# A change to a kernel

A Trainium2 kernel in Tile. Each change is traced through the code before it is run; then its result is given, and at the end why.

## The reference

~~~python
import jax, jax.numpy as jnp
from jax import lax
import numpy as np
D_MODEL = 1024
BATCH = 1
SEQ = 1024
DEPTH = 2
N_MIXERS = 2
NORM_EPS = 1e-5
DILATED_GROUPS = ((128, 1), (512, 4), (2048, 16))
N_GROUPS = len(DILATED_GROUPS)
ATTN_HEADS = 8
HEAD_DIM = D_MODEL // ATTN_HEADS
ATTN_WIDTH = ATTN_HEADS * HEAD_DIM
ATTN_IN = N_GROUPS * 3 * ATTN_WIDTH
ATTN_BLOCK = 128
ROPE_THETA = 10000.0
GLA_HEADS = 4
GLA_KEY_DIM = D_MODEL // 2
GLA_VAL_DIM = D_MODEL
GLA_DK = GLA_KEY_DIM // GLA_HEADS
GLA_DV = GLA_VAL_DIM // GLA_HEADS
GLA_GATE_RANK = 16
GLA_GATE_NORMALIZER = 16.0
GLA_CHUNK = 64
GLA_IN = 2 * GLA_KEY_DIM + 2 * GLA_VAL_DIM + GLA_GATE_RANK
D_FF = 4 * D_MODEL
kernel_name = "hybrid_dilated_attn_gla_sqrelu"
def rmsnorm(x, w):
    xf = x.astype(jnp.float32)
    y = xf * lax.rsqrt(jnp.mean(xf * xf, axis=-1, keepdims=True) + NORM_EPS)
    return (y * w.astype(jnp.float32)).astype(x.dtype)
def rope_tables(seq_len, dim):
    pos = jnp.arange(seq_len, dtype=jnp.float32)
    inv_freq = ROPE_THETA ** (-jnp.arange(0, dim, 2, dtype=jnp.float32) / dim)
    ang = pos[:, None] * inv_freq[None, :]
    return jnp.cos(ang), jnp.sin(ang)
def apply_rope(t, cos, sin):
    tf = t.astype(jnp.float32)
    half = tf.shape[-1] // 2
    t1, t2 = tf[..., :half], tf[..., half:]
    c = cos[None, :, None, :]
    s = sin[None, :, None, :]
    return jnp.concatenate([t1 * c - t2 * s, t2 * c + t1 * s], axis=-1)
def dilated_group_attention(q, k, v, dil, n_back):
    B, S, H, D = q.shape
    L = S // dil
    def to_res(t):
        return t.reshape(B, L, dil, H, D).transpose(0, 2, 3, 1, 4)
    C = min(ATTN_BLOCK, L)
    nb = -(-L // C)
    Lp = nb * C
    K = n_back + C
    qr = jnp.pad(to_res(q), ((0, 0), (0, 0), (0, 0), (0, Lp - L), (0, 0)))
    qr = qr.reshape(B, dil, H, nb, C, D)
    kv_pad = ((0, 0), (0, 0), (0, 0), (n_back, Lp - L), (0, 0))
    kr = jnp.pad(to_res(k), kv_pad)
    vr = jnp.pad(to_res(v), kv_pad)
    idx = jnp.arange(nb)[:, None] * C + jnp.arange(K)[None, :]
    kb = kr[:, :, :, idx, :]
    vb = vr[:, :, :, idx, :]
    s = jnp.einsum('bzhnqd,bzhnkd->bzhnqk', qr, kb)
    qi = jnp.arange(C)[:, None]
    kj = jnp.arange(K)[None, :]
    rel = qi - kj + n_back
    key_idx = jnp.arange(nb)[:, None, None] * C + kj[None] - n_back
    mask = (rel >= 0) & (rel <= n_back) & (key_idx >= 0)
    s = jnp.where(mask, s, -jnp.inf)
    m = jnp.max(s, axis=-1, keepdims=True)
    p = jnp.exp(s - m)
    l = jnp.sum(p, axis=-1)
    o = jnp.einsum('bzhnqk,bzhnkd->bzhnqd', p, vb) / l[..., None]
    lse = m[..., 0] + jnp.log(l)
    o = o.reshape(B, dil, H, Lp, D)[:, :, :, :L]
    o = o.transpose(0, 3, 1, 2, 4).reshape(B, S, H, D)
    lse = lse.reshape(B, dil, H, Lp)[:, :, :, :L]
    lse = lse.transpose(0, 3, 1, 2).reshape(B, S, H)
    return o, lse
def dilated_attention(h, w_in, w_out):
    B, S, _ = h.shape
    qkv = (h @ w_in).reshape(B, S, N_GROUPS, 3, ATTN_HEADS, HEAD_DIM)
    cos, sin = rope_tables(S, HEAD_DIM)
    outs, lses = [], []
    for g, (window, dil) in enumerate(DILATED_GROUPS):
        q = apply_rope(qkv[:, :, g, 0], cos, sin) * (HEAD_DIM ** -0.5)
        k = apply_rope(qkv[:, :, g, 1], cos, sin)
        v = qkv[:, :, g, 2].astype(jnp.float32)
        o_g, lse_g = dilated_group_attention(q, k, v, dil, window // dil)
        outs.append(o_g)
        lses.append(lse_g)
    alpha = jax.nn.softmax(jnp.stack(lses, axis=0), axis=0)
    o = jnp.sum(alpha[..., None] * jnp.stack(outs, axis=0), axis=0)
    return o.reshape(B, S, ATTN_WIDTH).astype(h.dtype) @ w_out
def gla_mixer(h, w_in, w_gate_up, b_gate, norm_w, w_out):
    B, S, _ = h.shape
    nc = S // GLA_CHUNK
    proj = h @ w_in
    s1 = GLA_KEY_DIM
    s2 = 2 * GLA_KEY_DIM
    s3 = s2 + GLA_VAL_DIM
    s4 = s3 + GLA_VAL_DIM
    q, k, v = proj[..., :s1], proj[..., s1:s2], proj[..., s2:s3]
    g_out, gate_lr = proj[..., s3:s4], proj[..., s4:]
    gk = gate_lr @ w_gate_up + b_gate
    log_a = jax.nn.log_sigmoid(gk.astype(jnp.float32)) / GLA_GATE_NORMALIZER
    def chunked(t, d):
        t = t.astype(jnp.float32).reshape(B, nc, GLA_CHUNK, GLA_HEADS, d)
        return t.transpose(0, 3, 1, 2, 4)
    qc = chunked(q, GLA_DK) * (GLA_DK ** -0.5)
    kc = chunked(k, GLA_DK)
    vc = chunked(v, GLA_DV)
    b = jnp.cumsum(chunked(log_a, GLA_DK), axis=-2)
    b_last = b[..., -1:, :]
    q_t = qc * jnp.exp(b)
    k_t = kc * jnp.exp(-b)
    causal = jnp.tril(jnp.ones((GLA_CHUNK, GLA_CHUNK), dtype=bool))
    A = jnp.where(causal, jnp.einsum('bhncd,bhnsd->bhncs', q_t, k_t), 0.0)
    o_intra = jnp.einsum('bhncs,bhnsv->bhncv', A, vc)
    U = jnp.einsum('bhncd,bhncv->bhndv', kc * jnp.exp(b_last - b), vc)
    decay = jnp.exp(b_last[..., 0, :])
    def step(state, inp):
        u, a = inp
        return a[..., None] * state + u, state
    init = jnp.zeros((B, GLA_HEADS, GLA_DK, GLA_DV), jnp.float32)
    _, s_prev = lax.scan(step, init, (jnp.moveaxis(U, 2, 0), jnp.moveaxis(decay, 2, 0)))
    s_prev = jnp.moveaxis(s_prev, 0, 2)
    o = o_intra + jnp.einsum('bhncd,bhndv->bhncv', q_t, s_prev)
    o = o.transpose(0, 2, 3, 1, 4).reshape(B, S, GLA_HEADS, GLA_DV)
    o = rmsnorm(o, norm_w)
    gate = jax.nn.silu(g_out.astype(jnp.float32)).reshape(B, S, GLA_HEADS, GLA_DV)
    o = (o * gate).reshape(B, S, GLA_VAL_DIM).astype(h.dtype)
    return o @ w_out
def sq_relu_mlp(h, w_up, w_down):
    a = jax.nn.relu(h @ w_up)
    return (a * a) @ w_down
def setup_inputs(seed: int = 0) -> dict:
    key = jax.random.key(seed)
    ks = jax.random.split(key, 16)
    n_attn = (DEPTH + 1) // N_MIXERS
    n_gla = DEPTH // N_MIXERS
    def w(k, shape, fan_in):
        return jax.random.normal(k, shape, jnp.float32) * (fan_in ** -0.5)
    def gain(k, shape):
        return 1.0 + 0.02 * jax.random.normal(k, shape, jnp.float32)
    return {
        "x": jax.random.normal(ks[0], (BATCH, SEQ, D_MODEL), jnp.float32),
        "norm_mix_w": gain(ks[1], (DEPTH, D_MODEL)),
        "norm_mlp_w": gain(ks[2], (DEPTH, D_MODEL)),
        "final_norm_w": gain(ks[3], (D_MODEL,)),
        "attn_w_in": w(ks[4], (n_attn, D_MODEL, ATTN_IN), D_MODEL),
        "attn_w_out": w(ks[5], (n_attn, ATTN_WIDTH, D_MODEL), ATTN_WIDTH),
        "gla_w_in": w(ks[6], (n_gla, D_MODEL, GLA_IN), D_MODEL),
        "gla_w_gate_up": w(ks[7], (n_gla, GLA_GATE_RANK, GLA_KEY_DIM), GLA_GATE_RANK),
        "gla_b_gate": 0.02 * jax.random.normal(ks[8], (n_gla, GLA_KEY_DIM), jnp.float32),
        "gla_norm_w": gain(ks[9], (n_gla, GLA_DV)),
        "gla_w_out": w(ks[10], (n_gla, GLA_VAL_DIM, D_MODEL), GLA_VAL_DIM),
        "mlp_w_up": w(ks[11], (DEPTH, D_MODEL, D_FF), D_MODEL),
        "mlp_w_down": w(ks[12], (DEPTH, D_FF, D_MODEL), D_FF),
    }
def reference(x, norm_mix_w, norm_mlp_w, final_norm_w, attn_w_in, attn_w_out,
              gla_w_in, gla_w_gate_up, gla_b_gate, gla_norm_w, gla_w_out,
              mlp_w_up, mlp_w_down):
    for i in range(DEPTH):
        h = rmsnorm(x, norm_mix_w[i])
        j = i // N_MIXERS
        if i % N_MIXERS == 0:
            x = x + dilated_attention(h, attn_w_in[j], attn_w_out[j])
        else:
            x = x + gla_mixer(h, gla_w_in[j], gla_w_gate_up[j], gla_b_gate[j],
                              gla_norm_w[j], gla_w_out[j])
        h = rmsnorm(x, norm_mlp_w[i])
        x = x + sq_relu_mlp(h, mlp_w_up[i], mlp_w_down[i])
    return rmsnorm(x, final_norm_w)
_drawn_inputs = setup_inputs
def setup_inputs(seed=0):
    import zlib
    import numpy as np
    out = dict(_drawn_inputs(seed))
    spreads = {}
    factors = {'norm_mix_w': 2.924,
     'final_norm_w': 9.054,
     'gla_b_gate': 8.0,
     'gla_norm_w': 20.291,
     'norm_mlp_w': 2.728}
    for name, (base, spread) in spreads.items():
        noise = np.random.default_rng([zlib.crc32(name.encode()), seed]).standard_normal(out[name].shape)
        drawn = base * np.exp(spread * noise) if base else spread * noise
        out[name] = __import__('jax').numpy.asarray(drawn.astype(out[name].dtype))
    for name, factor in factors.items():
        out[name] = (out[name] * factor).astype(out[name].dtype)
    return out
~~~

## The kernel

This version passes the check below.

~~~python
import math
from collections import deque
from contextlib import ExitStack
import concourse.bass as bass
import concourse.tile as tile
from concourse import mybir
from concourse._compat import with_exitstack
F32 = mybir.dt.float32
F32R = mybir.dt.float32r
BF16 = mybir.dt.bfloat16
U32 = mybir.dt.uint32
AF = mybir.ActivationFunctionType
OP = mybir.AluOpType
AX = mybir.AxisListType
PSUM = bass.MemoryType.PSUM
DRAM = bass.MemoryType.DRAM
P = 128
D = 1024
S = 1024
NB = S // P
KT = D // P
HEADS = 8
HD = 128
AW = HEADS * HD
NG = 3
FF = 4096
EPS = 1e-5
GH = 4
DK = 128
DV = 256
RANK = 16
CH = 64
GNORM = 16.0
NEG = -1e30
RAW = 4
@with_exitstack
def hybrid_trunk(ctx, tc, x, norm_mix, norm_mlp, norm_fin, a_in, a_out, g_in, g_up, g_b, g_nw,
                 g_out, m_up, m_down, tab, msk, gmask, ident_d, out):
    nc = tc.nc
    pe, act, dve, pool, sp = nc.tensor, nc.scalar, nc.vector, nc.gpsimd, nc.sync
    cst = ctx.enter_context(tc.tile_pool(name="cst", bufs=1))
    wk = ctx.enter_context(tc.tile_pool(name="wk", bufs=1))
    psp = ctx.enter_context(tc.tile_pool(name="psp", bufs=8, space=PSUM))
    drp = ctx.enter_context(tc.tile_pool(name="drp", bufs=1, space=DRAM))
    ctx.enter_context(tc.manual_schedule())
    def h8(shape, dt, name):
        return wk.tile(shape, dt, name=name, tag="h8", bufs=12)
    def k4(shape, dt, name):
        return wk.tile(shape, dt, name=name, tag="k4", bufs=20)
    def t2(shape, dt, name):
        return wk.tile(shape, dt, name=name, tag="t2", bufs=7)
    def r6(shape, name):
        return wk.tile(shape, F32, name=name, tag="r6", bufs=2)
    def sm(shape, name):
        return wk.tile(shape, F32, name=name, tag="sm", bufs=16)
    def bank(name):
        return psp.tile([P, 512], F32, name=name, tag="ps", bufs=8)
    now = [0]
    rate = [1]
    timed = []
    steps = deque()
    def later(n, fn):
        timed.append((now[0] + n, fn))
    def run_due():
        while True:
            due = next((e for e in timed if e[0] <= now[0]), None)
            if due is None:
                return
            timed.remove(due)
            due[1]()
    def tick():
        now[0] += 1
        run_due()
        for _ in range(rate[0]):
            if steps:
                steps.popleft()()
        W.pump()
    def faster(n):
        rate[0] = n
    def settle():
        while timed:
            now[0] += 1
            run_due()
    def drain_steps():
        while steps:
            steps.popleft()()
            now[0] += 1
            run_due()
    class Weights:
        def __init__(self):
            self.slots = []
            self.ndma = 0
            self.nprep = 0
            self.used = 0
            self.freed = 0
            self.limit = 5
            self.second = pool
            self.parts = {}
            self.raws = {}
        def add(self, src):
            self.slots.append(src)
        def dma(self):
            n = self.ndma
            if n < len(self.slots):
                self.ndma += 1
                src = self.slots[n]
                self.raws[n] = wk.tile([P] + list(src.shape[1:]), F32, name="raw", tag="raw", bufs=RAW)
                sp.dma_start(self.raws[n], src)
        def prep(self, eng=pool):
            n = self.nprep
            while self.ndma <= n:
                self.dma()
            src = self.raws.pop(n)
            self.nprep += 1
            hi = k4(list(src.shape), F32R, "whi")
            lo = k4(list(src.shape), F32R, "wlo")
            act.activation(hi, src, AF.Copy)
            eng.tensor_tensor(lo, src, hi.bitcast(F32), op=OP.subtract)
            self.parts[n] = (hi, lo)
        def pump(self):
            while self.ndma < min(self.nprep + RAW, len(self.slots)):
                self.dma()
            n = min(2, len(self.slots) - self.nprep, self.limit - self.nprep + self.freed)
            if n == 2:
                self.prep(dve)
            if n > 0:
                self.prep(self.second)
        def take(self, n):
            while self.nprep < self.used + n:
                self.prep(dve)
            got = [self.parts.pop(i) for i in range(self.used, self.used + n)]
            self.used += n
            return got
        def free(self, n):
            self.freed += n
    W = Weights()
    def cols(w, c0, n, k0=0, nk=KT):
        return w.rearrange("(kt p) c -> p kt c", p=P)[:, k0:k0 + nk, c0:c0 + n]
    def add_wide(w, c0):
        for j in range(4):
            W.add(cols(w, c0, 512, 2 * j, 2))
    def add_two(w, c0, c1):
        W.add(cols(w, c0, 128))
        W.add(cols(w, c1, 128))
    def add_rows(w, k0):
        for k in range(2):
            W.add(w[P * (k0 + k):P * (k0 + k + 1), :])
    a_in, a_out, g_in, g_out = a_in[0], a_out[0], g_in[0], g_out[0]
    def plan_mlp(i):
        up = lambda c: add_two(m_up[i], 256 * c, 256 * c + 128)
        down = lambda c: add_rows(m_down[i], 2 * c)
        nch = FF // 256
        up(0)
        for c in range(nch - 2):
            up(c + 1)
            down(c)
        up(nch - 1)
        down(nch - 2)
        down(nch - 1)
    for quad in range(2):
        for g in range(NG):
            add_wide(a_in, g * 3 * AW + 2 * AW + 512 * quad)
            for h in range(4 * quad, 4 * quad + 4):
                add_two(a_in, g * 3 * AW + HD * h, g * 3 * AW + AW + HD * h)
    for k in range(0, KT, 2):
        add_rows(a_out, k)
    plan_mlp(0)
    for pair in range(2):
        if pair == 1:
            add_two(g_in, 512 + DK * 2, DK * 2)
        add_wide(g_in, 1024 + 512 * pair)
        if pair == 0:
            W.add(cols(g_in, 3072, RANK))
        add_wide(g_in, 2048 + 512 * pair)
        for h in ((0, 1), (3,))[pair]:
            add_two(g_in, 512 + DK * h, DK * h)
    for k in range(0, KT, 2):
        add_rows(g_out, k)
    plan_mlp(1)
    ident = cst.tile([P, P], F32, name="ident")
    masks = cst.tile([P, 384], F32, name="masks")
    def load_norm_w(row):
        t = r6([P, D], "wbc")
        sp.dma_start(t, bass.AP(tensor=row.tensor, offset=row.offset, ap=[[0, P], [1, D]]))
        return t
    def mm3(ps, sh, sl, mh, ml, start, stop):
        pe.matmul(ps, sh, mh, start=start, stop=False)
        pe.matmul(ps, sh, ml, start=False, stop=False)
        pe.matmul(ps, sl, mh, start=False, stop=stop)
    def split(hi, lo, src, on_act=True):
        if on_act:
            act.activation(hi, src, AF.Copy)
        else:
            dve.tensor_copy(hi, src)
        dve.tensor_tensor(lo, src, hi.bitcast(F32), op=OP.subtract)
    def rstd_of(ss, n, scale):
        v = sm([P, n], "v")
        y = sm([P, n], "y")
        t = sm([P, n], "t")
        dve.tensor_scalar(v, ss, scale, EPS, op0=OP.mult, op1=OP.add)
        act.activation(t, v, AF.Ln)
        act.activation(y, t, AF.Exp, scale=-0.5)
        dve.tensor_tensor(t, y, y, op=OP.mult)
        dve.tensor_tensor(t, t, v, op=OP.mult)
        dve.tensor_scalar(t, t, -0.5, 1.5, op0=OP.mult, op1=OP.add)
        dve.tensor_tensor(y, y, t, op=OP.mult)
        return y
    def row_rstd(rows):
        n = len(rows)
        ss = sm([P, n], "ss")
        for i, r in enumerate(rows):
            junk = t2([P, D], BF16, "junk")
            act.activation(junk, r, AF.Square, accum_out=ss[:, i:i + 1])
        return rstd_of(ss, n, 1.0 / D)
    def new_hT():
        return ([h8([P, 2, S], F32R, "hTh") for _ in range(4)],
                [h8([P, 2, S], F32R, "hTl") for _ in range(4)])
    def norm_scale(rows, wbc):
        y = row_rstd(rows)
        xn = []
        for i, r in enumerate(rows):
            t = k4([P, D], F32, "xn")
            dve.scalar_tensor_tensor(t, r, y[:, i:i + 1], wbc, op0=OP.mult, op1=OP.mult)
            xn.append(t)
        return xn
    def transpose_pair(src, hi, lo):
        ps = bank("pT").rearrange("p (k t) -> p k t", k=2)
        for k in range(2):
            for i in range(2):
                pe.transpose(ps[:, k, 128 * i:128 * i + 128], src(k, i), ident)
        split(hi, lo, ps)
    def norm_T(xn, pair, hT):
        for kp in range(4):
            norm_T1(xn, pair, kp, hT)
    def norm_T1(xn, pair, kp, hT):
        transpose_pair(lambda k, i: xn[i][:, 256 * kp + 128 * k:256 * kp + 128 * k + 128],
                       hT[0][kp][:, :, 256 * pair:256 * pair + 256],
                       hT[1][kp][:, :, 256 * pair:256 * pair + 256])
    def mov(hT, kt, half):
        return tuple(t[kt // 2][:, kt % 2, 512 * half:512 * half + 512] for t in hT)
    def stat(hT, kt, lo, step=1):
        return tuple(t[kt // 2][:, kt % 2, lo:lo + (P - 1) * step + 1:step] for t in hT)
    def dense_T(w, hT, half, done, m=P):
        ps = bank("pd")
        for kt in range(KT):
            a, b = mov(hT, kt, half)
            mm3(ps[:m, :], w[0][:, kt, :], w[1][:, kt, :], a, b, kt == 0, kt == KT - 1)
            if kt == 3:
                tick()
        done(ps)
        tick()
    def values(blocks):
        w = W.take(4)
        V = [h8([P, 4, 512], F32, "V") for _ in range(2)]
        dense_wide(w, hT, blocks, lambda n, ps: act.activation(V[n // 4][:, n % 4, :], ps, AF.Copy), True)
        return V
    def dense_wide(w, hT, blocks, done, last=False):
        for n, (lo, step) in enumerate(blocks):
            ps = bank("pd")
            for kt in range(KT):
                a, b = stat(hT, kt, lo, step)
                wh, wl = w[kt // 2]
                mm3(ps, a, b, wh[:, kt % 2, :], wl[:, kt % 2, :], kt == 0, kt == KT - 1)
                if last and n == len(blocks) - 1 and kt % 2:
                    W.free(1)
                if kt == 3:
                    tick()
            done(n, ps)
            tick()
    act.preload_act_table_set("natural_log_exp_and_others")
    x0 = []
    for p in range(NB // 2):
        t = h8([P, 2, D], F32, "x0")
        for i in range(2):
            sp.dma_start(t[:, i, :], x[0, 256 * p + 128 * i:256 * p + 128 * i + 128, :])
        x0.append(t)
        if p == 0:
            wbc = load_norm_w(norm_mix[0])
            sp.dma_start(ident, ident_d)
            for _ in range(RAW):
                W.dma()
    sp.dma_start(masks, msk)
    hT = new_hT()
    V = None
    def first_values():
        w = None
        V = [h8([P, 4, 512], F32, "V") for _ in range(2)]
        xn = [norm_scale([x0[0][:, i, :]], wbc)[0] for i in range(2)]
        for p in range(NB // 2):
            if p == 0:
                for kp in range(4):
                    norm_T1(xn, 0, kp, hT)
                    W.prep(pool if kp % 2 else dve)
                w = W.take(4)
            else:
                norm_T(xn, p, hT)
            if p + 1 < NB // 2:
                xn = norm_scale([x0[p + 1][:, 0, :], x0[p + 1][:, 1, :]], wbc)
            dense_wide(w, hT, [(128 * b, 1) for b in (2 * p, 2 * p + 1)],
                       lambda n, ps, p=p: act.activation(V[p // 2][:, (2 * p + n) % 4, :], ps, AF.Copy),
                       p == NB // 2 - 1)
        return V
    og = [drp.tile([S, NG, HD + 2], F32, name=f"og{h}") for h in range(HEADS)]
    oscr = drp.tile([S, D], F32, name="oscr")
    xscr = drp.tile([S, D], F32, name="xscr")
    def rope(ps, half, g, dst):
        a = t2([P, 512], F32, "ra")
        b = t2([P, 512], F32, "rb")
        sl = slice(512 * half, 512 * half + 512)
        dve.tensor_tensor(a, ps, ctab[:, 0, sl], op=OP.mult)
        dve.tensor_tensor(b[0:64, :], ps[64:128, :], ctab[64:128, 1, sl], op=OP.mult)
        dve.tensor_tensor(b[64:128, :], ps[0:64, :], ctab[0:64, 1, sl], op=OP.mult)
        if g == 0:
            pool.tensor_tensor(dst[:, sl], a, b, op=OP.add)
        else:
            r = 4 if g == 1 else 8
            n = 512 // r
            o = dst.rearrange("p (r m) -> p r m", r=r)[:, :, n * half:n * half + n]
            pool.tensor_tensor(o, a.rearrange("p (m r) -> p r m", r=r),
                               b.rearrange("p (m r) -> p r m", r=r), op=OP.add)
    def blocks_of(g):
        if g == 0:
            return [(128 * b, 1) for b in range(NB)]
        if g == 1:
            return [(r + 512 * b, 4) for r in range(4) for b in range(2)]
        return [(r, 8) for r in range(8)]
    def keys_of(g, b):
        if g == 0:
            return (128 * (b - 1), 2, 0) if b else (0, 1, 128)
        if g == 1:
            return (256 * (b // 2), 2, 0) if b % 2 else (128 * b, 1, 128)
        return (128 * b, 1, 256)
    scale = HD ** -0.5
    def attention_unit(g, h, qT, kT, V):
        st = {}
        def s_step(j):
            ps = bank("pS").rearrange("p (i k) -> p i k", i=2)
            pt = k4([P, 2, 256], F32, "pt")
            if j % 2 == 0:
                st["row"] = t2([P, 4, HD + 2], F32, "orow")
            row = st["row"]
            st[j] = (pt, row)
            for i in range(2):
                b = 2 * j + i
                k0, n, m0 = keys_of(g, b)
                pe.matmul(ps[:, i, :128 * n], qT[:, 128 * b:128 * b + 128], kT[:, k0:k0 + 128 * n],
                          start=True, stop=True)
            for i in range(2):
                b = 2 * j + i
                k0, n, m0 = keys_of(g, b)
                r = 2 * (j % 2) + i
                dve.tensor_tensor_reduce(pt[:, i, :128 * n], ps[:, i, :128 * n], masks[:, m0:m0 + 128 * n],
                                         -scale, 1e38, op0=OP.add, op1=OP.min,
                                         accum_out=row[:, r, HD + 1:HD + 2])
                act.activation(pt[:, i, :128 * n], pt[:, i, :128 * n], AF.Exp, scale=-1.0,
                               bias=row[:, r, HD + 1:HD + 2], accum_out=row[:, r, HD:HD + 1])
        def t_step(j):
            pt, row = st[j]
            ps = bank("pP")
            pT = k4([P, 512], F32, "pT")
            n = 0
            for i in range(2):
                for s in range(keys_of(g, 2 * j + i)[1]):
                    pe.transpose(ps[:, 128 * n:128 * n + 128], pt[:, i, 128 * s:128 * s + 128], ident)
                    n += 1
            act.activation(pT[:, :128 * n], ps[:, :128 * n], AF.Copy)
            st[j] = (pT, row)
        def o_step(j):
            pT, row = st.pop(j)
            if j % 2 == 0:
                st["po"] = bank("pO").rearrange("p (b d) -> p b d", d=HD)
            po = st["po"]
            n = 0
            for i in range(2):
                b = 2 * j + i
                k0, nk, _ = keys_of(g, b)
                for s in range(nk):
                    kb = k0 // 128 + s
                    pe.matmul(po[:, 2 * (j % 2) + i, :], pT[:, 128 * n:128 * n + 128],
                              V[kb // 4][:, kb % 4, HD * (h % 4):HD * (h % 4) + HD],
                              start=(s == 0), stop=(s == nk - 1))
                    n += 1
            if j % 2:
                act.activation(row[:, :, 0:HD], po, AF.Copy)
                to = og[h][:, g, :]
                if g == 0:
                    sp.dma_start(to.rearrange("(b p) c -> p b c", p=P)[:, 2 * j - 2:2 * j + 2, :], row)
                elif g == 1:
                    for n in range(2):
                        sp.dma_start(to.rearrange("(b p r) c -> r p b c", p=P, r=4)[j - 1 + n],
                                     row[:, 2 * n:2 * n + 2, :])
                else:
                    sp.dma_start(to.rearrange("(p r) c -> p r c", r=8)[:, 2 * j - 2:2 * j + 2, :], row)
        return s_step, t_step, o_step
    pipe = deque()
    def push_unit(unit):
        for j in range(4):
            def step(j=j):
                unit[0](j)
                if len(pipe) >= 1:
                    pipe[-1][0][1](pipe[-1][1])
                if len(pipe) >= 2:
                    u, jj = pipe.popleft()
                    u[2](jj)
                pipe.append((unit, j))
            steps.append(step)
    def flush_pipe():
        def a():
            pipe[-1][0][1](pipe[-1][1])
            u, jj = pipe.popleft()
            u[2](jj)
        def b():
            u, jj = pipe.popleft()
            u[2](jj)
        steps.append(a)
        steps.append(b)
    def merge_load(h, half):
        rows = r6([P, 4, NG, HD + 2], "rows")
        sp.dma_start(rows, og[h][512 * half:512 * half + 512].rearrange("(t p) g c -> p t g c", p=P))
        return rows
    def merge_weights(rows):
        d = sm([P, 4, NG], "md")
        e = sm([P, 4, NG], "me")
        z = sm([P, 4], "mz")
        dve.tensor_reduce(z, rows[:, :, :, HD + 1], axis=AX.X, op=OP.min)
        dve.tensor_tensor(d, z.unsqueeze(2).to_broadcast([P, 4, NG]), rows[:, :, :, HD + 1], op=OP.subtract)
        act.activation(e, d, AF.Exp)
        return d, e, z
    def merge(rows, d, e, z):
        dve.tensor_tensor(d, e, rows[:, :, :, HD], op=OP.mult)
        dve.tensor_reduce(z, d, axis=AX.X, op=OP.add)
        dve.reciprocal(z, z)
        dve.tensor_tensor(e, e, z.unsqueeze(2).to_broadcast([P, 4, NG]), op=OP.mult)
        o12 = rows.rearrange("p t g c -> p (t g) c")[:, :, 0:HD]
        dve.tensor_tensor(o12, o12, e.rearrange("p t g -> p (t g)").unsqueeze(2).to_broadcast([P, NG * 4, HD]),
                          op=OP.mult)
        o = t2([P, 4, HD], F32, "om")
        pool.tensor_tensor(o, rows[:, :, 0, 0:HD], rows[:, :, 1, 0:HD], op=OP.add)
        pool.tensor_tensor(o, o, rows[:, :, 2, 0:HD], op=OP.add)
        return o
    def merges(h, done):
        rows, part = {}, {}
        def load(half):
            rows[half] = merge_load(h, half)
        def start(half):
            part[half] = merge_weights(rows[half])
        def finish(half):
            done(h, half, merge(rows.pop(half), *part.pop(half)))
        return load, start, finish
    def push_merges(g, h):
        if g == NG - 1:
            if h % 4 > 1:
                join(h - 2)
            if h % 4 > 0:
                joins[h - 1] = merges(h - 1, merged)
                load = joins[h - 1][0]
                steps.append(lambda: (load(0), load(1)))
    def join(h):
        load, start, finish = joins.pop(h)
        steps.append(lambda: start(0))
        steps.append(lambda: (finish(0), start(1)))
        steps.append(lambda: finish(1))
    joins = {}
    oT1 = {}
    def second(n, kp):
        if (n, kp) not in oT1:
            oT1[n, kp] = (k4([P, 2, 512], F32R, "o1h"), k4([P, 2, 512], F32R, "o1l"))
        return oT1[n, kp]
    def t_half1(p, kp, o):
        hi, lo = second(p // 2, kp)
        sl = slice(256 * (p % 2), 256 * (p % 2) + 256)
        transpose_pair(lambda k, i: o[i][:, 128 * k:128 * k + 128], hi[:, :, sl], lo[:, :, sl])
    def t_head(h, half, o):
        kp, k = divmod(h - 4, 2)
        hi, lo = second(half, kp)
        ps = bank("pT")
        for b in range(4):
            pe.transpose(ps[:, 128 * b:128 * b + 128], o[:, b, :], ident)
        split(hi[:, k, :], lo[:, k, :], ps)
    def merged(h, half, o):
        if h < 4:
            sp.dma_start(oscr[512 * half:512 * half + 512, HD * h:HD * h + HD].rearrange("(b p) c -> p b c", p=P), o)
        else:
            later(4, lambda: t_head(h, half, o))
    def ahead_h8(pairs):
        t = h8([P, 4, 512], F32, "ol")
        sp.dma_start(t, oscr[512 * pairs:512 * pairs + 512, 0:512].rearrange("(b p) c -> p b c", p=P))
        return [t[:, 0:2, :], t[:, 2:4, :]]
    def ahead_k4(p):
        t = k4([P, 2, 512], F32, "ol")
        sp.dma_start(t, oscr[256 * p:256 * p + 256, 0:512].rearrange("(b p) c -> p b c", p=P))
        return t
    for quad in range(2):
        for g in range(NG):
            if quad == 0 and g == 0:
                V = first_values()
                ctab = h8([P, 2, S], F32, "tab")
                sp.dma_start(ctab, tab)
            else:
                V = values(blocks_of(g))
            for h in range(4 * quad, 4 * quad + 4):
                if quad and g == NG - 1 and h == HEADS - 1:
                    ol = ahead_h8(0)
                if quad and g == NG - 1 and h == 5:
                    W.limit = 3
                w = W.take(2)
                qT = k4([P, S], F32, "qT")
                kT = k4([P, S], F32, "kT")
                for i, dst in enumerate((qT, kT)):
                    for half in range(2):
                        dense_T(w[i], hT, half, lambda ps, half=half, dst=dst: rope(ps, half, g, dst))
                    W.free(1)
                unit = attention_unit(g, h, qT, kT, V)
                if quad and g == NG - 1 and h == HEADS - 1:
                    break
                def start(unit=unit, g=g, h=h):
                    push_unit(unit)
                    push_merges(g, h)
                later(2, start)
            if quad == 0 or g < NG - 1:
                settle()
                flush_pipe()
        if quad == 0:
            joins[3] = merges(3, merged)
            join(2)
            load = joins[3][0]
            steps.append(lambda load=load: (load(0), load(1)))
            steps.append(lambda: None)
            steps.append(lambda: None)
            join(3)
    reached = set()
    def drain_to(mark):
        while mark not in reached:
            steps.popleft()()
            now[0] += 1
            run_due()
    def tail(unit):
        before = len(steps)
        push_unit(unit)
        flush_pipe()
        u = [steps.pop() for _ in range(len(steps) - before)][::-1]
        join(HEADS - 3)
        j = [steps.pop() for _ in range(3)][::-1]
        a, b = (merges(h, merged) for h in (HEADS - 2, HEADS - 1))
        steps.extend([
            u[0], j[0], u[1], j[1], u[2], lambda: a[0](0), u[3], j[2], u[4], lambda: None,
            u[5], lambda: None, lambda: None, lambda: b[0](0), lambda: a[1](0), lambda: None,
            lambda: a[2](0), lambda: a[0](1), lambda: None, lambda: b[1](0), lambda: None, lambda: b[2](0),
            lambda: reached.add((0, 0)), lambda: b[0](1), lambda: a[1](1), lambda: None,
            lambda: a[2](1), lambda: None, lambda: b[1](1), lambda: None,
            lambda: b[2](1), lambda: reached.add((0, 1))])
    tail(unit)
    def out_proj(layer, src_x, wbc_row, o):
        oT = ([h8([P, 2, S], F32R, "oTh") for _ in range(2)], [h8([P, 2, S], F32R, "oTl") for _ in range(2)])
        xs = [h8([P, 2, D], F32, "xs") for _ in range(4)]
        def load_x(tb):
            if tb < NB:
                sp.dma_start(xs[tb // 2][:, tb % 2, :], src_x[128 * tb:128 * tb + 128, :])
        load_x(0)
        load_x(1)
        def turn(p):
            if p < 4:
                t = o[p]() if callable(o[p]) else o[p]
                for kp in range(2):
                    transpose_pair(lambda k, i: t[:, i, 256 * kp + 128 * k:256 * kp + 128 * k + 128],
                                   oT[0][kp][:, :, 256 * p:256 * p + 256], oT[1][kp][:, :, 256 * p:256 * p + 256])
        rate[0] = 2 - layer
        W.limit = 4
        W.second = pool if layer else dve
        turn(0)
        w = W.take(4)
        def add_block(tb, lhs, w, n):
            last = tb == NB - 1 and n == 1
            ps = bank("pd")
            for k in range(4):
                a, b = lhs(k)
                wh, wl = w[k]
                mm3(ps, a, b, wh[:, 512 * n:512 * n + 512], wl[:, 512 * n:512 * n + 512], k == 0, k == 3)
                if last:
                    W.free(1)
            xx = xs[tb // 2][:, tb % 2, 512 * n:512 * n + 512]
            dve.tensor_tensor(xx, ps, xx, op=OP.add)
            tick()
        for tb in range(NB):
            if tb % 2 == 0:
                turn(tb // 2 + 1)
                if layer and tb < 4:
                    o.append(ahead_k4(tb // 2 + 2))
                if not layer and tb == 0:
                    o.extend(ahead_h8(1))
            load_x(tb + 2)
            if tb == NB - 2:
                W.limit = 6
            for n in range(2):
                add_block(tb, lambda k: tuple(t[k // 2][:, k % 2, 128 * tb:128 * tb + 128] for t in oT), w, n)
        drain_to((layer, 0))
        W.second = pool
        W.limit = 5
        w = W.take(4)
        wbc = load_norm_w(wbc_row)
        hT = new_hT()
        for tb in range(NB):
            if tb == 2:
                drain_to((layer, 1))
            for n in range(2):
                add_block(tb, lambda k: tuple(t[:, k % 2, 128 * (tb % 4):128 * (tb % 4) + 128]
                                              for t in oT1[tb // 4, k // 2]), w, n)
            if tb % 2:
                norm_after(xs, tb // 2, wbc, hT, 4 if tb < NB - 1 else 3)
        oT1.clear()
        rate[0] = 1
        return xs, hT
    def norm_after(xs, pair, wbc, hT, lag, spill=None):
        xn = norm_scale([xs[pair][:, 0, :], xs[pair][:, 1, :]], wbc)
        if spill is not None:
            sp.dma_start(spill[256 * pair:256 * pair + 256, :].rearrange("(i p) d -> p i d", p=P), xs[pair])
        later(lag, lambda: norm_T(xn, pair, hT))
    def mlp(xs, hT, next_norm, spill, final):
        nch = FF // 256
        aT = {}
        def up(c):
            w = W.take(2)
            aT[c] = [(k4([P, S], F32R, "ah"), k4([P, S], F32R, "al")) for _ in range(2)]
            for half in range(2):
                if half == 1:
                    settle()
                for f in range(2):
                    def done(ps, f=f, half=half):
                        sl = slice(512 * half, 512 * half + 512)
                        r = t2([P, 512], F32, "r")
                        hi, lo = aT[c][f]
                        act.activation(r, ps, AF.Relu)
                        dve.scalar_tensor_tensor(r, ps, 0.0, r, op0=OP.max, op1=OP.mult)
                        act.activation(hi[:, sl], r, AF.Copy)
                        pool.tensor_tensor(lo[:, sl], r, hi[:, sl].bitcast(F32), op=OP.subtract)
                    dense_T(w[f], hT, half, done)
            W.free(2)
        def down(chunks, after=None):
            w = W.take(2 * len(chunks))
            a = [t for c in chunks for t in aT.pop(c)]
            nf = len(a)
            for tb in range(NB):
                for n in range(2):
                    ps = bank("pd")
                    for f in range(nf):
                        hi, lo = (t[:, 128 * tb:128 * tb + 128] for t in a[f])
                        wh, wl = (t[:, 512 * n:512 * n + 512] for t in w[f])
                        mm3(ps, hi, lo, wh, wl, f == 0, f == nf - 1)
                        if tb == NB - 1 and n == 1:
                            W.free(1)
                    xx = xs[tb // 2][:, tb % 2, 512 * n:512 * n + 512]
                    dve.tensor_tensor(xx, ps, xx, op=OP.add)
                    if n or nf > 2:
                        tick()
                    if after is not None:
                        after(tb, n)
        up(0)
        for c in range(nch - 2):
            up(c + 1)
            down([c])
        W.limit = 6
        up(nch - 1)
        W.limit = 5
        wbc = load_norm_w(next_norm)
        if final:
            sums = {}
            def after(tb, n):
                if n == 0:
                    sums[tb] = sm([P, 2], "ss")
                ss = sums[tb]
                r = xs[tb // 2][:, tb % 2, :]
                junk = t2([P, 512], F32, "junk")
                act.activation(junk, r[:, 512 * n:512 * n + 512], AF.Square, accum_out=ss[:, n:n + 1])
                if n == 0:
                    return
                def rest():
                    v = sm([P, 1], "v")
                    dve.tensor_tensor(v, ss[:, 0:1], ss[:, 1:2], op=OP.add)
                    y = rstd_of(v, 1, 1.0 / D)
                    o = k4([P, D], F32, "fin")
                    for j in range(2):
                        sl = slice(512 * j, 512 * j + 512)
                        dve.scalar_tensor_tensor(o[:, sl], r[:, sl], y[:, 0:1], wbc[:, sl], op0=OP.mult, op1=OP.mult)
                        if tb == NB - 1:
                            sp.dma_start(out[0, 128 * tb:128 * tb + 128, sl], o[:, sl])
                    if tb < NB - 1:
                        sp.dma_start(out[0, 128 * tb:128 * tb + 128, :], o)
                later(1, rest)
            down([nch - 2, nch - 1], after)
            settle()
            return None
        hT2 = new_hT()
        def after(tb, n):
            if tb % 2 and n:
                norm_after(xs, tb // 2, wbc, hT2, 4, spill)
        down([nch - 2, nch - 1], after)
        return hT2
    xs, hT = out_proj(0, x[0], norm_mlp[0], ol)
    hT = mlp(xs, hT, norm_mix[1], xscr, False)
    gc = r6([P, 1412], "gc")
    gup, reset, gnw = gc[:RANK, 0:512], gc[:, 512:1024], gc[:, 1024:1280]
    gm, bgate = gc[:, 1280:1408].bitcast(U32), gc[:, 1408:1412]
    sp.dma_start(gm, gmask)
    sp.dma_start(bgate, g_b[0].rearrange("(h p) -> p h", p=P))
    sp.dma_start(gup, g_up[0])
    sp.dma_start(gnw, bass.AP(tensor=g_nw.tensor, offset=g_nw.offset, ap=[[0, P], [1, DV]]))
    zero = cst.tile([P, DV], F32, name="zero")
    pool.memset(zero, 0.0)
    pool.memset(reset, 1.0)
    pool.memset(reset.rearrange("p (c s) -> p c s", s=CH)[:, :, 0:1], 0.0)
    AM = k4([P, NB, P], F32, "AM")
    pool.memset(AM, 0.0)
    nat = [(128 * b, 1) for b in range(NB)]
    lrT = None
    def gla_unit(h, V, G, q_t, k_t, kd, dec):
        st = {"S": {0: zero}}
        hc = DV * (h % 2)
        def a_step(j):
            ps = bank("pA").rearrange("p (b c) -> p b c", c=P)
            for i in range(4):
                b = 4 * j + i
                pe.matmul(ps[:, i, :], k_t[:, 128 * b:128 * b + 128], q_t[:, 128 * b:128 * b + 128],
                          start=True, stop=True)
            dve.copy_predicated(AM[:, 4 * j:4 * j + 4, :], gm[:, None, :].to_broadcast([P, 4, P]), ps)
        def u_step(b):
            cs = [c for c in (2 * b, 2 * b + 1) if c < 2 * NB - 1]
            ps = {c: bank("pU")[:, :DV] for c in cs}
            for c in cs:
                i = c % 2
                pe.matmul(ps[c], kd[64 * i:64 * i + 64, b, :], V[b // 4][64 * i:64 * i + 64, b % 4, hc:hc + DV],
                          start=True, stop=True)
            for c in cs:
                if c % 4 == 0:
                    st["Sb"] = k4([P, 4, DV], F32, "Sb")
                new = st["Sb"][:, c % 4, :]
                dve.scalar_tensor_tensor(new, st["S"][c], dec[:, c:c + 1], ps[c],
                                         op0=OP.mult, op1=OP.add)
                st["S"][c + 1] = new
        def o_step(b):
            po = bank("pO")
            for i in range(2):
                c = 2 * b + i
                pe.matmul(po[64 * i:64 * i + 64, :DV], q_t[:, 64 * c:64 * c + 64], st["S"][c],
                          start=True, stop=False, skip_group_check=True)
            pe.matmul(po[:, :DV], AM[:, b, :], V[b // 4][:, b % 4, hc:hc + DV], start=False, stop=True,
                      skip_group_check=True)
            ss = sm([P, 1], "gss")
            y = t2([P, DV], F32, "gy")
            act.activation(y, po[:, :DV], AF.Square, accum_out=ss)
            def scaled():
                r = rstd_of(ss, 1, 1.0 / DV)
                dve.scalar_tensor_tensor(y, po[:, :DV], r[:, 0:1], G[b // 4][:, b % 4, hc:hc + DV],
                                         op0=OP.mult, op1=OP.mult)
                if h == GH - 1:
                    head3[b] = y
                else:
                    sp.dma_start(oscr[128 * b:128 * b + 128, DV * h:DV * h + DV], y)
            later(1, scaled)
        def start():
            a_step(0)
            a_step(1)
            u_step(0)
        steps.append(start)
        for b in range(NB):
            def s(b=b):
                if h == GH - 1 and b % 2 == 0:
                    head2[b // 2] = load_y(b // 2)
                o_step(b)
                if b + 1 < NB:
                    u_step(b + 1)
            steps.append(s)
            if h == GH - 1 and b in (3, 5):
                steps.append(lambda p=(b - 3) // 2: t_y(p))
        if h == GH - 1:
            steps.append(lambda: reached.add((1, 0)))
            for p in (2, 3):
                steps.append(lambda: None)
                steps.append(lambda p=p: t_y(p))
            steps.append(lambda: reached.add((1, 1)))
    head2, head3 = {}, {}
    def load_y(p):
        t = t2([P, 2, DV], F32, "yl")
        sp.dma_start(t, oscr[256 * p:256 * p + 256, 512:512 + DV].rearrange("(b p) c -> p b c", p=P))
        return t
    def t_y(p):
        t = head2.pop(p)
        t_half1(p, 0, [t[:, i, :] for i in range(2)])
        t_half1(p, 1, [head3.pop(2 * p), head3.pop(2 * p + 1)])
    def gla_out_gates():
        w = W.take(4)
        G = [h8([P, 4, 512], F32, "gG") for _ in range(2)]
        def g_done(n, ps):
            e = t2([P, 512], F32, "ge")
            act.activation(e, ps, AF.Exp, scale=-1.0)
            dve.tensor_scalar(e, e, 1.0, None, op0=OP.add)
            dve.reciprocal(e, e)
            dve.tensor_tensor(e, ps, e, op=OP.mult)
            pool.tensor_tensor(G[n // 4][:, n % 4, :].rearrange("p (h v) -> p h v", v=DV),
                               e.rearrange("p (h v) -> p h v", v=DV),
                               gnw[:, None, :].to_broadcast([P, 2, DV]), op=OP.mult)
        dense_wide(w, hT, nat, g_done, True)
        return G
    def gates(h, half, dec):
        eb = k4([P, 2, 512], F32, "eb")
        ed = t2([P, 512], F32, "ed")
        a = t2([P, 512], F32, "ga")
        m = t2([P, 512], F32, "gmn")
        ch = lambda t: t.rearrange("p (c s) -> p c s", s=CH)
        def first():
            ps = bank("pg")
            pe.matmul(ps, gup[:, DK * h:DK * h + DK], lrT[:RANK, 512 * half:512 * half + 512], start=True, stop=True)
            act.activation(a, ps, AF.Abs, bias=bgate[:, h:h + 1])
            dve.tensor_scalar(m, ps, bgate[:, h:h + 1], 0.0, op0=OP.add, op1=OP.min)
            act.activation(a, a, AF.Exp, scale=-1.0)
            act.activation(a, a, AF.Ln, bias=1.0)
            pool.tensor_tensor(m, m, a, op=OP.subtract)
        def second():
            dve.tensor_tensor_scan(a, reset, m, 0.0, op0=OP.mult, op1=OP.add)
            pool.tensor_tensor(ch(m), ch(a)[:, :, CH - 1:CH].to_broadcast([P, 512 // CH, CH]), ch(a), op=OP.subtract)
            act.activation(eb[:, 0, :], a, AF.Exp, scale=1.0 / GNORM)
            act.activation(eb[:, 1, :], a, AF.Exp, scale=-1.0 / GNORM)
        def third():
            act.activation(ed, m, AF.Exp, scale=1.0 / GNORM)
            dve.tensor_copy(dec[:, 8 * half:8 * half + 8], ch(eb[:, 0, :])[:, :, CH - 1])
        first()
        later(2, second)
        later(3, third)
        return eb[:, 0, :], eb[:, 1, :], ed
    ready = {}
    def start_gates(n):
        if n < 2 * GH:
            h, half = divmod(n, 2)
            if half == 0:
                ready[h] = (sm([P, 16], "dec"), {})
            ready[h][1][half] = gates(h, half, ready[h][0])
    def gla_keys(h):
        dec, got = ready[h]
        w = W.take(2)
        q_t = k4([P, S], F32, "q_t")
        k_t = k4([P, S], F32, "k_t")
        kd = k4([P, NB, DK], F32, "kd")
        for half in range(2):
            sl = slice(512 * half, 512 * half + 512)
            eb, enb, ed = got.pop(half)
            def k_done(ps, sl=sl, half=half):
                kdT = t2([P, 512], F32, "kdT")
                dve.tensor_tensor(kdT, ps, ed, op=OP.mult)
                dve.tensor_tensor(k_t[:, sl], ps, enb, op=OP.mult)
                def kd_T():
                    pk = bank("pk").rearrange("p (b d) -> p b d", d=DK)
                    for i in range(4):
                        pe.transpose(pk[:, i, :], kdT[:, 128 * i:128 * i + 128], ident)
                    act.activation(kd[:, 4 * half:4 * half + 4, :], pk, AF.Copy)
                later(2, kd_T)
            def q_done(ps, sl=sl):
                dve.scalar_tensor_tensor(q_t[:, sl], ps, DK ** -0.5, eb, op0=OP.mult, op1=OP.mult)
            start_gates(2 * h + half + 1)
            dense_T(w[0], hT, half, k_done)
            if h == GH - 1 and half:
                ol.extend(ahead_k4(p) for p in range(2))
            dense_T(w[1], hT, half, q_done)
        W.free(2)
        return q_t, k_t, kd, dec
    ol = []
    V = values(nat)
    w = W.take(1)
    lrT = k4([P, S], F32, "lrT")
    for half in range(2):
        dense_T(w[0], hT, half, lambda ps, half=half: act.activation(
            lrT[:RANK, 512 * half:512 * half + 512], ps[:RANK, :], AF.Copy), m=RANK)
    W.free(1)
    start_gates(0)
    G = gla_out_gates()
    W.limit = 3
    for h in range(2):
        gla_unit(h, V, G, *gla_keys(h))
    keys = gla_keys(2)
    W.limit = 5
    V = values(nat)
    G = gla_out_gates()
    W.limit = 3
    gla_unit(2, V, G, *keys)
    gla_unit(3, V, G, *gla_keys(3))
    W.limit = 5
    xs, hT = out_proj(1, xscr, norm_mlp[1], ol)
    mlp(xs, hT, norm_fin, None, True)
_INS = ["x", "norm_mix_w", "norm_mlp_w", "final_norm_w", "attn_w_in", "attn_w_out", "gla_w_in",
        "gla_w_gate_up", "gla_b_gate", "gla_norm_w", "gla_w_out", "mlp_w_up", "mlp_w_down"]
def _tables():
    import numpy as np
    inv = (10000.0 ** (-np.arange(0, HD, 2, dtype=np.float64) / HD)).astype(np.float32)
    ang = (np.arange(S, dtype=np.float32)[:, None] * inv[None, :]).astype(np.float32)
    cos, sin = np.cos(ang).T, np.sin(ang).T
    tab = np.empty((P, 2, S), np.float32)
    tab[:64, 0], tab[64:, 0] = cos, cos
    tab[:64, 1], tab[64:, 1] = sin, -sin
    q = np.arange(P)[:, None]
    k = np.arange(256)[None, :]
    msk = np.zeros((P, 384), np.float32)
    rel = P + q - k
    msk[:, :256] = np.where((rel >= 0) & (rel <= P), 0.0, NEG)
    m = np.arange(P)[None, :]
    msk[:, 256:] = np.where((m <= q) & ((q - m) % 2 == 0), 0.0, NEG)
    s, c = np.arange(P)[:, None], np.arange(P)[None, :]
    gmask = ((s <= c) & (s // CH == c // CH)).astype(np.uint32)
    return {"tab": tab, "msk": msk, "gmask": gmask, "ident": np.eye(P, dtype=np.float32)}
def kernel(**inputs):
    import numpy as _np
    import concourse.bacc as _bacc
    import concourse.tile as _tile
    from concourse import mybir as _mybir
    from concourse.bass_utils import run_bass_kernel_spmd as _run
    nc = _bacc.Bacc("TRN2", target_bir_lowering=False, num_devices=1, dynamic_dma_scratch_size=1024)
    arrays, args = {}, []
    given = [(n, _np.ascontiguousarray(inputs[n])) for n in _INS] + list(_tables().items())
    for name, a in given:
        arrays[f"in_{name}_dram"] = a
        args.append(nc.dram_tensor(f"in_{name}_dram", a.shape, _mybir.dt.from_np(a.dtype), kind="ExternalInput").ap())
    args.append(nc.dram_tensor("out_0_dram", (1, S, D), F32, kind="ExternalOutput").ap())
    with _tile.TileContext(nc) as tc:
        hybrid_trunk(tc, *args)
    r = _run(nc, [arrays], core_ids=[0])
    return r.results[0]["out_0_dram"]
~~~

## The check

Each version is built for the chip and then run in the instruction-level simulator with its race detector on. The run must end, and the outputs must be finite and agree with the reference within bounds. A version can fail by a data race, a semaphore race, a deadlock, NaN or inf, wrong values, a read of memory that it has not written, or a refusal by the build. The simulator fills memory that was never written with NaN and refuses most reads of bytes that still belong to an earlier tile. Tile gives a tile its slot at its first write; tiles of one tag take their slots in the order in which the code first writes them, while other ready work may be reordered; a deadlock over slots is found when the kernel is built.

## Change 1, to the kernel above

~~~diff
--- before.py
+++ after.py
@@ -501,6 +501,7 @@
             for h in range(4 * quad, 4 * quad + 4):
                 if quad and g == NG - 1 and h == HEADS - 1:
                     ol = ahead_h8(0)
+                    rate[0] = 2
                 if quad and g == NG - 1 and h == 5:
                     W.limit = 3
                 w = W.take(2)
@@ -514,8 +515,14 @@
                 if quad and g == NG - 1 and h == HEADS - 1:
                     break
                 def start(unit=unit, g=g, h=h):
+                    before = len(steps)
                     push_unit(unit)
-                    push_merges(g, h)
+                    if g == NG - 1:
+                        u = [steps.pop() for _ in range(len(steps) - before)][::-1]
+                        push_merges(g, h)
+                        j = [steps.pop() for _ in range(len(steps) - before)][::-1]
+                        for n in range(4):
+                            steps.extend(u[n:n + 1] + j[n:n + 1])
                 later(2, start)
             if quad == 0 or g < NG - 1:
                 settle()
@@ -589,7 +596,7 @@
                 if not layer and tb == 0:
                     o.extend(ahead_h8(1))
             load_x(tb + 2)
-            if tb == NB - 2:
+            if tb == NB - 4:
                 W.limit = 6
             for n in range(2):
                 add_block(tb, lambda k: tuple(t[k // 2][:, k % 2, 128 * tb:128 * tb + 128] for t in oT), w, n)
~~~

### Trace

1. The hunks in order.
   - Hunk 1 sets `rate[0] = 2` for the last head of quad 1, so that two queued steps run per tick there.
   - Hunk 2 reorders the queue when `g == NG - 1`. It pops the four unit steps `u`, calls `push_merges`, pops its steps `j`, and alternates u0, j0, u1, j1 and so on. It touches the order of `og[h]` DRAM accesses, tags r6, sm, t2, k4 and the PSUM tag.
   - Hunk 3 raises `W.limit` to 6 at block 4 instead of 6 in `out_proj`. It touches tag k4 (20 slots).

2. Hunk 2, the pops. With `before` taken first, `push_unit` appends 4 steps and 4 are popped and reversed into order. `range(len(steps) - before)` is evaluated once, after `push_merges`, so j holds exactly what it appended: 0 steps for h%4=0, 1 for h%4=1, and 4 for h%4=2 or 3. Since j never exceeds 4, the loop of 4 loses no step.

3. When is `og[h]` complete? Each unit step runs `unit[0](j)`, then the t_step of the previous entry, then the o_step of the one before that. For quad 0, g=2, the pipe starts empty, because `flush_pipe()` ran after g=1.
   - Head 0: u0 does s(0). u1 does s(1), t(0). u2 does s(2), t(1), o(0). u3 does s(3), t(2), o(1). The pipe then holds (0,2) and (0,3).
   - Head 1: u0 does s(0), t of (0,3), o of (0,2). u1 does t of (1,0), o of (0,3).
   
   For g=2, o_step with odd j stores `[:, 2 * j - 2:2 * j + 2, :]`. Thus o(1) stores residues 0..3 during head 0's u3, and o(3) stores residues 4..7 during head 1's u1.

4. Does the load follow that store? For h=1, `if h % 4 > 1` is false, and the second branch appends only `steps.append(lambda: (load(0), load(1)))` for head 0. So j is `[load]`, and n=0 of the new loop puts it directly after u0. The order is u0, load, u1, u2, u3. Before the change it was u0, u1, u2, u3, load.

5. `merge_load` reads `og[h][512 * half:512 * half + 512]` for all three groups and all HD+2 columns. When it is emitted for head 0, group 2 of every token with index mod 8 in 4..7 has no store in the program yet. In each half that is 256 of 512 tokens, 130 floats each. `og` tiles have their own names, each is allocated once, and only o_step writes group 2, so those DRAM bytes were never written. Dependencies follow the order in which instructions are traced: the later store becomes a write after this read and is held behind it. No schedule supplies the data. The finding is certain for head 0, and again for head 4 in quad 1 at h=5.

6. Heads with four j steps. For h=2, j = start0, finish0/start1, finish1, load, giving load(1) after u3. Head 1's o(3) runs in u1, so that load is covered. The merge of head 0 at h=2 uses rows loaded at h=1, and `tensor_reduce(z, rows[:, :, :, HD + 1], ...)` consumes the unwritten group-2 column.

7. Hunk 1. Does the doubled rate overtake a producer? Steps remain FIFO. `join(HEADS - 3)` in `tail` needs `joins[5]`, which is set when h=6's start runs two ticks into head 7; head 7's eight ticks cover that. `ahead_h8(0)` reads `oscr`, whose quad-0 merges were queued long before. Order is preserved.

8. Hunk 3, layer 1, where k4 is tightest. One step of unit 2 is left, then unit 3 runs one step per tick, so block 4's first tick runs s5. Live tiles then: 8 weight halves, AM, q_t, kd, two Sb, and four o1 tiles from `t_y(0)`, 17 in all; k_t died in `a_step`. Two preps want 4 more, 21 against 20. The last tile in order is the pool's `lo`. PE can reach o_step(6) in s6, which releases the older Sb; ACT and DVE are not behind that Pool wait. No slot cycle appears.

9. Hunk 3, layer 0. Blocks 0 to 3 give 8 ticks of two steps, past `u[5]`, so pt and pT are finished. Twelve weight halves plus eight o1 tiles make 20, which fits.

10. The slot questions leave no build failure in sight. The decisive fault is hunk 2's load after u0 for h%4=1, which reads half of group 2's rows from DRAM before any store to them exists. The first such read should be for head 0. NaN would follow it through the minimum and exponentials, but the read of never-written memory is the earlier event. The accesses are ordered, wrongly, so a race is not the expected report.

Verdict before the run: it reads memory that it has not written, or goes out of bounds (chance of passing: 3 in 100).

### Result

The version produced NaN or inf.

~~~text
NonfiniteError: og0_103 has 33280 nan elements, 16.666666666666664%
~~~

## Trying a fix

Step 5 found this fault. The 33280 NaN elements of `og0` are 256 rows times 130 floats. They are 1/6 of one half's load, 512 times 3 times 130. A repair must queue a lone load after u1; aligning `j` with the last unit steps does so for both quads.

~~~diff
--- before.py
+++ after.py
@@ -522,6 +522,8 @@
                         push_merges(g, h)
                         j = [steps.pop() for _ in range(len(steps) - before)][::-1]
-                        for n in range(4):
-                            steps.extend(u[n:n + 1] + j[n:n + 1])
+                        k = 4 - len(j)
+                        steps.extend(u[:k])
+                        for n in range(len(j)):
+                            steps.extend([u[k + n], j[n]])
                 later(2, start)
             if quad == 0 or g < NG - 1:
~~~

With one merge step the order is u0, u1, u2, u3, load, so the last store of `og[h - 1]` is traced first; with four the alternation stays. The patch adds no tiles. What remains is the risk that the NaN hid: `t2` with two `om` and two `orow` tiles plus `ra` and `rb` is six of seven, and `k4` in layer 1 stands at 21 against 20, where the last tile waits for a release that does not depend on it. Chance of passing: 84 in 100.

The patched version passed the check.

The run confirms that the load's place in the queue was the fault, and shows no second one behind the NaN; the patched version was not run on a chip. The patch cures the fault: the load is traced after the store it reads. It gives up hunk 2's interleaving for heads with one merge step, whose load follows u3 again, though by the code a place right after u1 would do (not run). Hunks 1 and 3 passed only together with the rest, so neither is proven alone.

## Why change 1 failed

Tile orders a read behind the writes traced before it, never behind one traced later, so each load of `og` must be queued after the step that emits the last store to it. In the kernel before the change, `push_merges` appended its steps after all four unit steps, which kept the producer before the reader.

A chip would be harmed (not run): by the code, the merge would use stale DRAM bytes for those rows, whatever they hold.

The trace in hindsight. The forecast was right that the version fails and at which load, but its verdict named the wrong kind: the check reported NaN or inf, not a read of unwritten memory. Steps 3 to 5 decided the cause, and they hold. Step 10 is false in "NaN would follow it through the minimum and exponentials, but the read of never-written memory is the earlier event": the message counts NaN in `og0` itself, in a block the size of one loaded half, so the non-finite report came at the load, before any arithmetic. The patched version still has hunks 1 and 3 and passes, so the queue-rate and k4 slot doubts of steps 7 to 9 bring no failure in it. Step 6's order for heads with four merge steps is also unchanged by the patch. The head 4 repeat was not seen in a run, since the check stopped at head 0.

To carry over. When a change interleaves the steps of a software pipeline with their consumers, find the step in which the previous unit's last store is emitted, and check every length of the interleaved list, the short one included, for a load placed before it.
